# Regrouping the low-rank alpha path of the even mixer: token tiles by block in `alt`, `alow` and `wup`

A Trainium2 kernel in Tile, reviewed for correctness before it was run.

## The reference

~~~python
import math, functools
import jax, jax.numpy as jnp
from jax import lax
import numpy as np
D_MODEL = 1024
BATCH = 1
SEQ = 1024
DEPTH = 2
DEC_BATCH = 8
DEC_SEQ = 4
PAST_LEN = 8192
PAGE_SIZE = 128
N_META = 16
N_EVEN = (DEPTH + 1) // 2
N_ODD = DEPTH // 2
H_A = 4
DK_A = 128
DV_A = 128
H_B = 4
DK_B = 64
DV_B = 128
GLA_RANK = 16
GLA_TAU = 16.0
LA_CHUNK = 32
D_INNER = 2 * D_MODEL
HEAD_P = 64
H_C = D_INNER // HEAD_P
D_STATE = 128
N_GROUPS = 4
D_CONV = 4
CONV_DIM = D_INNER + 2 * N_GROUPS * D_STATE
SSD_CHUNK = 64
D_FF = -(-8 * D_MODEL // (3 * 256)) * 256
EPS = 1e-6
IN_EVEN = 2 * H_A * DK_A + 2 * H_A * DV_A + 2 * H_B * DK_B + 2 * H_B * DV_B + GLA_RANK
OUT_EVEN = H_A * DV_A + H_B * DV_B
IN_ODD = D_INNER + CONV_DIM + H_C
kernel_name = 'hybrid_hgrn2_gla_mamba2_step'
def rmsnorm(x, w):
    xf = x.astype(jnp.float32)
    y = xf * lax.rsqrt(jnp.mean(xf * xf, axis=-1, keepdims=True) + EPS)
    return (y * w.astype(jnp.float32)).astype(x.dtype)
def run_segments(scan_fn, arrays, state, seg_lens):
    outs = []
    start = 0
    for length in seg_lens:
        o, state = scan_fn(*[a[:, start:start + length] for a in arrays], state)
        outs.append(o)
        start += length
    return jnp.concatenate(outs, axis=1), state
def gated_linear_scan(q, k, v, log_f, s0):
    f32 = jnp.float32
    b, t, h, dk = q.shape
    dv = v.shape[-1]
    c = math.gcd(t, LA_CHUNK)
    n = t // c
    qc = q.astype(f32).reshape(b, n, c, h, dk)
    kc = k.astype(f32).reshape(b, n, c, h, dk)
    vc = v.astype(f32).reshape(b, n, c, h, dv)
    cum = jnp.cumsum(log_f.astype(f32).reshape(b, n, c, h, dk), axis=2)
    last = cum[:, :, -1:]
    q_e = qc * jnp.exp(cum)
    k_e = kc * jnp.exp(-cum)
    k_end = kc * jnp.exp(last - cum)
    causal = jnp.tril(jnp.ones((c, c), dtype=bool))
    scores = jnp.where(causal, jnp.einsum('bnihk,bnjhk->bnhij', q_e, k_e), 0.0)
    o_intra = jnp.einsum('bnhij,bnjhv->bnihv', scores, vc)
    u = jnp.einsum('bnjhk,bnjhv->bnhkv', k_end, vc)
    decay = jnp.exp(last[:, :, 0])
    def step(s, inp):
        d_n, u_n = inp
        return d_n[..., None] * s + u_n, s
    s_last, s_start = lax.scan(step, s0.astype(f32), (jnp.moveaxis(decay, 1, 0), jnp.moveaxis(u, 1, 0)))
    s_start = jnp.moveaxis(s_start, 0, 1)
    o_inter = jnp.einsum('bnihk,bnhkv->bnihv', q_e, s_start)
    return (o_intra + o_inter).reshape(b, t, h, dv), s_last
def ssd_scan(x, dt, bm, cm, s0, a_neg):
    f32 = jnp.float32
    b, t, h, p = x.shape
    g, ds = bm.shape[2], bm.shape[3]
    r = h // g
    c = math.gcd(t, SSD_CHUNK)
    n = t // c
    xc = x.astype(f32).reshape(b, n, c, g, r, p)
    dtc = dt.astype(f32).reshape(b, n, c, g, r)
    bc = bm.astype(f32).reshape(b, n, c, g, ds)
    cc = cm.astype(f32).reshape(b, n, c, g, ds)
    cum = jnp.cumsum(dtc * a_neg.reshape(g, r), axis=2)
    cum_t = jnp.moveaxis(cum, 2, -1)
    diff = cum_t[..., :, None] - cum_t[..., None, :]
    causal = jnp.tril(jnp.ones((c, c), dtype=bool))
    decay_ij = jnp.exp(jnp.where(causal, diff, -jnp.inf))
    xdt = xc * dtc[..., None]
    cb = jnp.einsum('bnigs,bnjgs->bngij', cc, bc)
    y_intra = jnp.einsum('bngrij,bnjgrp->bnigrp', cb[:, :, :, None] * decay_ij, xdt)
    decay_end = jnp.exp(cum[:, :, -1:] - cum)
    u = jnp.einsum('bnjgrp,bnjgs->bngrps', xdt * decay_end[..., None], bc)
    chunk_decay = jnp.exp(cum[:, :, -1])
    def step(s, inp):
        d_n, u_n = inp
        return d_n[..., None, None] * s + u_n, s
    s_init = s0.astype(f32).reshape(b, g, r, p, ds)
    s_last, s_start = lax.scan(step, s_init, (jnp.moveaxis(chunk_decay, 1, 0), jnp.moveaxis(u, 1, 0)))
    s_start = jnp.moveaxis(s_start, 0, 1)
    y_inter = jnp.einsum('bnigs,bngrps->bnigrp', cc, s_start) * jnp.exp(cum)[..., None]
    return (y_intra + y_inter).reshape(b, t, h, p), s_last.reshape(b, h, p, ds)
def even_mixer(h, s_hgrn, s_gla, seg, lb, w_in, w_alpha_up, b_alpha, norm_a, norm_b, w_out):
    f32 = jnp.float32
    b, t, _ = h.shape
    wa_k, wa_v, wb_k, wb_v = H_A * DK_A, H_A * DV_A, H_B * DK_B, H_B * DV_B
    sizes = [wa_k, wa_k, wa_v, wa_v, wb_k, wb_k, wb_v, wb_v, GLA_RANK]
    idx = [int(v) for v in np.cumsum(sizes)[:-1]]
    qa, fa, ia, ga, qb, kb, vb, gb, alow = jnp.split(h @ w_in, idx, axis=-1)
    lbh = lb.reshape(H_A, DK_A)
    f_a = lbh + (1.0 - lbh) * jax.nn.sigmoid(fa.astype(f32).reshape(b, t, H_A, DK_A))
    o_a, s_a = run_segments(gated_linear_scan,
                            [qa.reshape(b, t, H_A, DK_A), 1.0 - f_a, ia.reshape(b, t, H_A, DV_A), jnp.log(f_a)],
                            s_hgrn, seg)
    o_a = rmsnorm(o_a, norm_a) * jax.nn.silu(ga.astype(f32).reshape(b, t, H_A, DV_A))
    log_alpha = jax.nn.log_sigmoid((alow @ w_alpha_up + b_alpha).astype(f32)) / GLA_TAU
    o_b, s_b = run_segments(gated_linear_scan,
                            [qb.reshape(b, t, H_B, DK_B) * (DK_B ** -0.5), kb.reshape(b, t, H_B, DK_B),
                             vb.reshape(b, t, H_B, DV_B), log_alpha.reshape(b, t, H_B, DK_B)],
                            s_gla, seg)
    o_b = rmsnorm(o_b, norm_b) * jax.nn.silu(gb.astype(f32).reshape(b, t, H_B, DV_B))
    o = jnp.concatenate([o_a.reshape(b, t, wa_v), o_b.reshape(b, t, wb_v)], axis=-1).astype(h.dtype)
    return o @ w_out, s_a, s_b
def odd_mixer(h, s_ssm, s_conv, seg, w_in, conv_w, conv_b, dt_bias, a_log, d_skip, norm_w, w_out):
    f32 = jnp.float32
    b, t, _ = h.shape
    z, xbc, dt = jnp.split(h @ w_in, [D_INNER, D_INNER + CONV_DIM], axis=-1)
    xpad = jnp.concatenate([s_conv.astype(xbc.dtype), xbc], axis=1)
    new_conv = xpad[:, t:]
    conv = conv_b.astype(f32) + sum(xpad[:, k:k + t].astype(f32) * conv_w[k].astype(f32) for k in range(D_CONV))
    xbc = jax.nn.silu(conv)
    xs, bm, cm = jnp.split(xbc, [D_INNER, D_INNER + N_GROUPS * D_STATE], axis=-1)
    xs = xs.reshape(b, t, H_C, HEAD_P)
    bm = bm.reshape(b, t, N_GROUPS, D_STATE)
    cm = cm.reshape(b, t, N_GROUPS, D_STATE)
    dt = jax.nn.softplus(dt.astype(f32) + dt_bias.astype(f32))
    a_neg = -jnp.exp(a_log.astype(f32))
    y, s_new = run_segments(functools.partial(ssd_scan, a_neg=a_neg), [xs, dt, bm, cm], s_ssm, seg)
    y = y + d_skip.astype(f32)[:, None] * xs
    y = y.reshape(b, t, D_INNER) * jax.nn.silu(z.astype(f32))
    y = rmsnorm(y.reshape(b, t, N_GROUPS, D_INNER // N_GROUPS), norm_w.reshape(N_GROUPS, D_INNER // N_GROUPS))
    return y.reshape(b, t, D_INNER).astype(h.dtype) @ w_out, s_new, new_conv
def swiglu(x, w_gate, w_up, w_down):
    return (jax.nn.silu(x @ w_gate) * (x @ w_up)) @ w_down
def trunk(x, seg, st_hgrn, st_gla, st_ssm, st_conv, lb_all,
          norm_mix_pre, norm_mix_post, norm_ffn_pre, norm_ffn_post,
          ev_w_in, ev_w_alpha_up, ev_b_alpha, ev_norm_a, ev_norm_b, ev_w_out,
          od_w_in, od_conv_w, od_conv_b, od_dt_bias, od_a_log, od_d_skip, od_norm, od_w_out,
          ffn_w_gate, ffn_w_up, ffn_w_down):
    new_hgrn, new_gla, new_ssm, new_conv = [], [], [], []
    for l in range(DEPTH):
        hn = rmsnorm(x, norm_mix_pre[l])
        if l % 2 == 0:
            e = l // 2
            mix, s_a, s_b = even_mixer(hn, st_hgrn[e], st_gla[e], seg, lb_all[l],
                                       ev_w_in[e], ev_w_alpha_up[e], ev_b_alpha[e],
                                       ev_norm_a[e], ev_norm_b[e], ev_w_out[e])
            new_hgrn.append(s_a)
            new_gla.append(s_b)
        else:
            o = l // 2
            mix, s_c, c_c = odd_mixer(hn, st_ssm[o], st_conv[o], seg, od_w_in[o], od_conv_w[o], od_conv_b[o],
                                      od_dt_bias[o], od_a_log[o], od_d_skip[o], od_norm[o], od_w_out[o])
            new_ssm.append(s_c)
            new_conv.append(c_c)
        x = x + rmsnorm(mix.astype(x.dtype), norm_mix_post[l])
        ff = swiglu(rmsnorm(x, norm_ffn_pre[l]), ffn_w_gate[l], ffn_w_up[l], ffn_w_down[l])
        x = x + rmsnorm(ff.astype(x.dtype), norm_ffn_post[l])
    return x, jnp.stack(new_hgrn), jnp.stack(new_gla), jnp.stack(new_ssm), jnp.stack(new_conv)
def setup_inputs(seed: int = 0) -> dict:
    key = jax.random.key(seed)
    ks = jax.random.split(key, 32)
    f32 = jnp.float32
    def nrm(k, shape, scale):
        return jax.random.normal(k, shape, f32) * scale
    def gain(k, shape):
        return 1.0 + 0.05 * jax.random.normal(k, shape, f32)
    dt0 = jnp.exp(jax.random.uniform(ks[21], (N_ODD, H_C), f32, math.log(1e-3), math.log(1e-1)))
    return {
        'x_prompt': nrm(ks[0], (BATCH, SEQ, D_MODEL), 1.0),
        'x_sample': nrm(ks[1], (DEC_BATCH, DEC_SEQ, D_MODEL), 1.0),
        'state_hgrn': nrm(ks[2], (N_EVEN, DEC_BATCH, H_A, DK_A, DV_A), 0.5),
        'state_gla': nrm(ks[3], (N_EVEN, DEC_BATCH, H_B, DK_B, DV_B), 0.5),
        'state_ssm': nrm(ks[4], (N_ODD, DEC_BATCH, H_C, HEAD_P, D_STATE), 0.5),
        'state_conv': nrm(ks[5], (N_ODD, DEC_BATCH, D_CONV - 1, CONV_DIM), 1.0),
        'meta_tokens': nrm(ks[6], (N_META, D_MODEL), 1.0),
        'hgrn_gamma': nrm(ks[7], (DEPTH + 1, H_A * DK_A), 0.5),
        'norm_mix_pre': gain(ks[8], (DEPTH, D_MODEL)),
        'norm_mix_post': gain(ks[9], (DEPTH, D_MODEL)),
        'norm_ffn_pre': gain(ks[10], (DEPTH, D_MODEL)),
        'norm_ffn_post': gain(ks[11], (DEPTH, D_MODEL)),
        'ev_w_in': nrm(ks[12], (N_EVEN, D_MODEL, IN_EVEN), D_MODEL ** -0.5),
        'ev_w_alpha_up': nrm(ks[13], (N_EVEN, GLA_RANK, H_B * DK_B), GLA_RANK ** -0.5),
        'ev_b_alpha': nrm(ks[14], (N_EVEN, H_B * DK_B), 0.1),
        'ev_norm_a': gain(ks[15], (N_EVEN, DV_A)),
        'ev_norm_b': gain(ks[16], (N_EVEN, DV_B)),
        'ev_w_out': nrm(ks[17], (N_EVEN, OUT_EVEN, D_MODEL), OUT_EVEN ** -0.5),
        'od_w_in': nrm(ks[18], (N_ODD, D_MODEL, IN_ODD), D_MODEL ** -0.5),
        'od_conv_w': nrm(ks[19], (N_ODD, D_CONV, CONV_DIM), D_CONV ** -0.5),
        'od_conv_b': nrm(ks[20], (N_ODD, CONV_DIM), 0.02),
        'od_dt_bias': dt0 + jnp.log(-jnp.expm1(-dt0)),
        'od_a_log': jnp.log(jax.random.uniform(ks[22], (N_ODD, H_C), f32, 1.0, 16.0)),
        'od_d_skip': gain(ks[23], (N_ODD, H_C)),
        'od_norm': gain(ks[24], (N_ODD, D_INNER)),
        'od_w_out': nrm(ks[25], (N_ODD, D_INNER, D_MODEL), D_INNER ** -0.5),
        'ffn_w_gate': nrm(ks[26], (DEPTH, D_MODEL, D_FF), D_MODEL ** -0.5),
        'ffn_w_up': nrm(ks[27], (DEPTH, D_MODEL, D_FF), D_MODEL ** -0.5),
        'ffn_w_down': nrm(ks[28], (DEPTH, D_FF, D_MODEL), D_FF ** -0.5),
    }
def reference(x_prompt, x_sample, state_hgrn, state_gla, state_ssm, state_conv, meta_tokens, hgrn_gamma,
              norm_mix_pre, norm_mix_post, norm_ffn_pre, norm_ffn_post,
              ev_w_in, ev_w_alpha_up, ev_b_alpha, ev_norm_a, ev_norm_b, ev_w_out,
              od_w_in, od_conv_w, od_conv_b, od_dt_bias, od_a_log, od_d_skip, od_norm, od_w_out,
              ffn_w_gate, ffn_w_up, ffn_w_down):
    f32 = jnp.float32
    lb_all = jnp.cumsum(jax.nn.softmax(hgrn_gamma.astype(f32), axis=0), axis=0)
    w = (norm_mix_pre, norm_mix_post, norm_ffn_pre, norm_ffn_post,
         ev_w_in, ev_w_alpha_up, ev_b_alpha, ev_norm_a, ev_norm_b, ev_w_out,
         od_w_in, od_conv_w, od_conv_b, od_dt_bias, od_a_log, od_d_skip, od_norm, od_w_out,
         ffn_w_gate, ffn_w_up, ffn_w_down)
    bp, sp = x_prompt.shape[0], x_prompt.shape[1]
    meta = jnp.broadcast_to(meta_tokens.astype(x_prompt.dtype)[None], (bp, N_META, D_MODEL))
    xp = jnp.concatenate([meta, x_prompt], axis=1)
    z_hgrn = jnp.zeros((N_EVEN, bp, H_A, DK_A, DV_A), f32)
    z_gla = jnp.zeros((N_EVEN, bp, H_B, DK_B, DV_B), f32)
    z_ssm = jnp.zeros((N_ODD, bp, H_C, HEAD_P, D_STATE), f32)
    z_conv = jnp.zeros((N_ODD, bp, D_CONV - 1, CONV_DIM), x_prompt.dtype)
    yp, hgrn_p, gla_p, ssm_p, conv_p = trunk(xp, (N_META, sp), z_hgrn, z_gla, z_ssm, z_conv, lb_all, *w)
    ys, hgrn_s, gla_s, ssm_s, conv_s = trunk(x_sample, (x_sample.shape[1],), state_hgrn, state_gla,
                                             state_ssm, state_conv, lb_all, *w)
    return (yp[:, N_META:], ys, hgrn_p, gla_p, ssm_p, conv_p, hgrn_s, gla_s, ssm_s, conv_s)
_drawn_inputs = setup_inputs
def setup_inputs(seed=0):
    import zlib
    import numpy as np
    out = dict(_drawn_inputs(seed))
    spreads = {}
    factors = {}
    for name, (base, spread) in spreads.items():
        noise = np.random.default_rng([zlib.crc32(name.encode()), seed]).standard_normal(out[name].shape)
        drawn = base * np.exp(spread * noise) if base else spread * noise
        out[name] = __import__('jax').numpy.asarray(drawn.astype(out[name].dtype))
    for name, factor in factors.items():
        out[name] = (out[name] * factor).astype(out[name].dtype)
    return out
~~~

## The kernel before

This version failed with a data race:

~~~text
PsumBankConflict: PSUM bank conflict (core 0): PE WRITE(ps_2555) and the earlier PE WRITE(ps_2555) both use PSUM bank 2, partitions 0-31, and nothing orders them: the earlier instruction is PE instruction #1356 and engine PE is only synchronized with PE instructions through #1352. PSUM collision: two Tensor Engine matmuls from different row tiles (stationary operands at SBUF partitions 0 and 32, tiling mode 32x128) write the same PSUM bank quadrant (partitions 0-127 and 0-127) without ordering. The PE array runs different row tiles of one tiling mode concurrently; on trn2 this is NRT error 1004 (PSUM_COLLISION) at 4 or more fp32 columns per matmul and silently wrong sums at 1-2 columns. Order the two with a semaphore wait, or put them on different banks. (neuron-cc's scheduler fences such pairs, in a pass concourse does not run; Tile serializes the accesses to each PSUM bank.)
Prior Instruction I-2556 :  PE Matmult wait:S[Activation_49]>=295 out=[dt.float32@ps_2555_set:[[512, 128], [1, 48]]] in=[dt.float32@alow_2538_set:[[1072, 32], [1, 48]], dt.float32@wup_149_set:[[256, 32], [1, 128]]] start_tensor_calc=True stop_tensor_calc=True tile_size=(32, 128) tile_position=(0, 0) 
Current Instruction I-2557 :  PE Matmult out=[dt.float32@ps_2555_set+48:[[512, 128], [1, 128]]] in=[dt.float32@alow_2538_set+34304:[[1072, 32], [1, 128]], dt.float32@wup_149_set+8192:[[256, 32], [1, 128]]] start_tensor_calc=True stop_tensor_calc=True tile_size=(32, 128) tile_position=(32, 0) 
~~~

Parts that the change does not touch are left out, as marked.

~~~python
from contextlib import ExitStack
import numpy as np
import concourse.bass as bass
import concourse.bacc as bacc
import concourse.tile as tile
from concourse import mybir
from concourse.bass_utils import run_bass_kernel_spmd
F32 = mybir.dt.float32
F32R = mybir.dt.float32r
AF = mybir.ActivationFunctionType
ALU = mybir.AluOpType
PSUM = bass.MemoryType.PSUM
DRAM = bass.MemoryType.DRAM
P = 128
T = 1072
KD = 8
BLKS = ((0, 304), (304, 384), (688, 384))
EPS = 1e-6
EXPMAX = 4.0e18
SAMPLES = {t: (t - 1,) for t in range(1, 9)}
STRIPS = 29
STRIP = 1072
VA = 264
VT = ((0, 1, 2), (3, 4, 5), (6, 7, 8))
class Weights:
# ... lines 26 to 32 left out
    def _load(self):
        c = self.core
        src = self.seq[self.rpos]
        r = c.raw_p.tile([P, 4 * VA], F32, tag="raw", name="raw")[:, :src.shape[-1]]
# ... lines 37 to 39 left out
    def pump(self, limit):
        c = self.core
        while self.done < len(self.seq) and self.done - self.pos < limit and len(c.free) >= 2 + self.reserve:
# ... lines 43 to 46 left out
            w = r.shape[-1]
            c.nc.scalar.activation(out=hi.t[:, :w], in_=r, func=AF.Copy)
            c.nc.vector.tensor_tensor(out=lo.t[:, :w], in0=r, in1=hi.t[:, :w].bitcast(F32), op=ALU.subtract)
            self.ready[self.done] = (hi, lo)
# ... lines 51 to 67 left out
class Strip:
    def __init__(self, core, i, dt, name):
        self.i = i
        self.t = core.arena.tile([P, STRIP], dt, tag=f"s{i}", name=name)
class Core:
    def __init__(self, ctx, tc, I, O):
        self.tc, self.nc = tc, tc.nc
        self.I, self.O = I, O
        E = ctx.enter_context
        self.const = E(tc.tile_pool(name="const", bufs=1))
        self.arena = E(tc.tile_pool(name="arena", bufs=1))
        self.raw_p = E(tc.tile_pool(name="rawp", bufs=2))
        self.tmp_p = E(tc.tile_pool(name="tmp", bufs=10))
        self.ev = E(tc.tile_pool(name="ev", bufs=2))
        self.ps_p = E(tc.tile_pool(name="ps", bufs=1, space=PSUM))
        self.dram = E(tc.tile_pool(name="dram", bufs=1, space=DRAM))
        self.free = list(range(STRIPS))
        self.xh = self.const.tile([P, KD, T], F32R, name="xh")
        self.xl = self.const.tile([P, KD, T], F32R, name="xl")
        self.ones = self.const.tile([P, P], F32, name="ones")
        self.nc.gpsimd.memset(self.ones, 1.0 / 1024)
        self.eps = self.const.tile([P, 2], F32, name="eps")
        self.nc.gpsimd.memset(self.eps[:, 0:1], EPS)
        self.nc.gpsimd.memset(self.eps[:, 1:2], 4 * EPS)
        self.oh = self.dram.tile([P, 16, T], F32, name="oh")
        self.ol = self.dram.tile([P, 16, T], F32, name="ol")
        self.psn = self.rsn = 0
    def constants(self):
        self.nw = self.load_const("nw", [P, 8, KD])
        self.ident = self.load_const("ident", [P, P])
        self.mask_c = self.load_const("mask_c", [P, P], mybir.dt.int32)
        self.mask_f = self.load_const("mask_f", [P, P], mybir.dt.int32)
        self.mask_s = self.load_const("mask_s", [48, 48], mybir.dt.int32)
        self.onehot = self.load_const("onehot", [96, 8])
    def load_const(self, name, shape, dt=F32):
        t = self.const.tile(shape, dt, name="c_" + name)
# ... lines 104 to 113 left out
    def tmp(self, n=384, dt=F32):
        t = self.tmp_p.tile([P, 384], dt, tag="t", name="t")
        return t[:, :n]
    def ps(self, n=512):
# ... lines 118 to 120 left out
        return self.ps_p.tile([P, 512], F32, tag=tag, name="ps")[:, :n]
    nps = 8
    tables = False
    def mm3(self, out, w, x, first, last):
        nc = self.nc
        (wh, wl), (xh, xl) = w, x
        nc.tensor.matmul(out, lhsT=wh, rhs=xh, start=first, stop=False)
        nc.tensor.matmul(out, lhsT=wl, rhs=xh, start=False, stop=False)
        nc.tensor.matmul(out, lhsT=wh, rhs=xl, start=False, stop=last)
    def proj(self, unit, b):
        c0, n = BLKS[b]
        ps = self.ps(n)
        hi, lo = unit
        for k in range(KD):
            s = slice(k * P, (k + 1) * P)
            self.mm3(ps, (hi.t[:, s], lo.t[:, s]),
                     (self.xh[:, k, c0:c0 + n], self.xl[:, k, c0:c0 + n]), k == 0, k == KD - 1)
        return ps
    def split(self, src, hi, lo):
        self.nc.scalar.activation(out=hi, in_=src, func=AF.Copy)
        self.nc.vector.tensor_tensor(out=lo, in0=src, in1=hi.bitcast(F32), op=ALU.subtract)
    def rstd(self, ss, n, inv=None, eps=EPS):
        nc = self.nc
        self.rsn = 1 - self.rsn
        mean = self.bank(("kt", "sc")[self.rsn])[:, :n]
        mm = nc.tensor.matmul(mean, lhsT=self.ones if inv is None else inv, rhs=ss, start=True, stop=True)
        if self.tables:
            self.lnexp(mm)
# ... lines 149 to 156 left out
    def lnexp(self, after=None):
# ... lines 158 to 160 left out
        else:
            self.tc.add_manual_dep(p.ins, after.ins.name, mybir.DependencyInfo(
# ... lines 163 to 214 left out
    def kblock(self, units, src, acc, b, first):
        nc = self.nc
        c0, n = BLKS[b]
        for m0 in range(0, KD, KBW):
            ms = range(m0, m0 + KBW)
            pss = [self.ps(n) for m in ms]
            for i, (hi, lo) in enumerate(units):
                for m, ps in zip(ms, pss):
                    s = slice(m * P, (m + 1) * P)
                    self.mm3(ps, (hi.t[:, s], lo.t[:, s]),
                             (src[2 * i].t[:, c0:c0 + n], src[2 * i + 1].t[:, c0:c0 + n]),
                             i == 0, i == len(units) - 1)
            for m, ps in zip(ms, pss):
                a = acc[m].t[:, c0:c0 + n]
                if first:
                    nc.scalar.activation(out=a, in_=ps, func=AF.Copy)
                else:
                    nc.vector.tensor_tensor(out=a, in0=a, in1=ps, op=ALU.add)
                yield
    def ffn(self, W, side, order=(0, 1, 2)):
        self.tables = True
        acc = None
        for g, m in enumerate(FFG):
# ... lines 238 to 280 left out
    def sigmoid(self, ps, n):
        nc = self.nc
        s = self.tmp(n)
        nc.scalar.activation(out=s, in_=ps, func=AF.Exp, scale=-1.0)
        nc.vector.tensor_scalar(out=s, in0=s, scalar1=EXPMAX, scalar2=None, op0=ALU.min)
        nc.scalar.activation(out=s, in_=s, func=AF.Ln, bias=1.0)
        nc.scalar.activation(out=s, in_=s, func=AF.Exp, scale=-1.0)
        return s
    def stack(self, dst, src, lo):
        nc = self.nc
        hi = 96 - 32 * lo
        nc.scalar.activation(out=dst[0:32], in_=src[0:32], func=AF.Copy)
        nc.scalar.activation(out=dst[hi:hi + 32], in_=src[0:32], func=AF.Copy)
        nc.vector.tensor_tensor(out=dst[32 * lo:32 * lo + 32], in0=src[0:32], in1=dst[0:32].bitcast(F32), op=ALU.subtract)
    def even_setup(self):
        nc, I = self.nc, self.I
        self.rm = self.strip(F32, "rm")
        nc.sync.dma_start(out=self.rm.t, in_=I["rm_even"])
        self.small = self.ev.tile
        gam = self.ev.tile([P, 3, 4], F32, name="gam", bufs=1)
        nc.sync.dma_start(out=gam, in_=I["gam"])
        mx = self.ev.tile([P, 4], F32, name="gmx", bufs=1)
        nc.vector.tensor_tensor(out=mx, in0=gam[:, 0, :], in1=gam[:, 1, :], op=ALU.max)
        nc.vector.tensor_tensor(out=mx, in0=mx, in1=gam[:, 2, :], op=ALU.max)
        nc.vector.tensor_tensor(out=gam, in0=gam, in1=mx.unsqueeze(1).to_broadcast([P, 3, 4]), op=ALU.subtract)
        nc.scalar.activation(out=gam, in_=gam, func=AF.Exp)
        sm = self.ev.tile([P, 4], F32, name="gsm", bufs=1)
        nc.vector.tensor_tensor(out=sm, in0=gam[:, 0, :], in1=gam[:, 1, :], op=ALU.add)
        nc.vector.tensor_tensor(out=sm, in0=sm, in1=gam[:, 2, :], op=ALU.add)
        nc.vector.reciprocal(out=sm, in_=sm)
        self.lb = self.ev.tile([P, 4], F32, name="lb", bufs=1)
        self.oml = self.ev.tile([P, 4], F32, name="oml", bufs=1)
        nc.vector.tensor_tensor(out=self.lb, in0=gam[:, 0, :], in1=sm, op=ALU.mult)
        nc.vector.tensor_scalar(out=self.oml, in0=self.lb, scalar1=-1.0, scalar2=1.0, op0=ALU.mult, op1=ALU.add)
        self.balpha = self.ev.tile([P, 2], F32, name="balpha", bufs=1)
        nc.sync.dma_start(out=self.balpha, in_=I["balpha"])
        self.wup = self.ev.tile([P, 256], F32, name="wup", bufs=1)
        nc.sync.dma_start(out=self.wup, in_=I["wup"])
        self.hnorm = self.ev.tile([P, 2], F32, name="hnorm", bufs=1)
        nc.sync.dma_start(out=self.hnorm, in_=I["hnorm"])
        self.inv128 = self.ev.tile([P, P], F32, name="inv128", bufs=1)
        nc.gpsimd.memset(self.inv128, 1.0 / 128)
        self.m0 = self.ev.tile([48, 2, 48], F32, name="m0", bufs=1)
        nc.gpsimd.memset(self.m0, 0.0)
        self.alt = self.ev.tile([P, 9 * 32], F32, name="alt", bufs=1)
        nc.gpsimd.memset(self.alt, 0.0)
        self.mi = self.ki = self.si = 0
    def scan_setup(self):
        self.mring = self.strip(F32, "mring")
        self.nc.gpsimd.memset(self.mring.t[:, :1024], 0.0)
        self.wa = self.strip(F32, "wa")
        self.wc = self.strip(F32, "wc")
        self.kvs = [self.strip(F32R, "kvs") for _ in range(2)]
    def even_units(self):
        I = self.I
        u = lambda n, a, b: [I[n][j] for j in range(a, b)]
        s = u("ev_f", 0, 2) + u("ev_v", 0, 2) + u("ev_q", 0, 2)
        s += u("ev_f", 2, 4) + u("ev_v", 2, 4) + u("ev_q", 2, 4)
        s += u("ev_g", 0, 2) + u("ev_kb", 0, 1) + u("ev_vb", 0, 2) + u("ev_qb", 0, 1)
        s += u("ev_g", 2, 4) + u("ev_kb", 1, 2) + u("ev_vb", 2, 4) + u("ev_qb", 1, 2)
        s += u("ev_gb", 0, 4) + u("ev_out", 0, 8)
        return s
    def new_pair(self, i):
# ... lines 344 to 348 left out
        pr.d1 = self.ev.tile([P, pr.nk, 17], F32, name="d1")
        pr.d2 = self.ev.tile([P, pr.nk, 17], F32, name="d2")
        pr.es = self.ev.tile([P, pr.nk, 17], F32, name="es")
        pr.ess = self.ev.tile([P, pr.nk, 8], F32, name="ess", bufs=4)
# ... lines 353 to 355 left out
    def decay(self, pr, i, b):
        nc = self.nc
        c0, n = BLKS[b]
        E = pr.E[i].t[:, c0:c0 + n]
# ... lines 360 to 375 left out
        K = pr.K[i].t[:, c0:c0 + n]
        if pr.gla:
            nc.scalar.activation(out=K, in_=E, func=AF.Exp, scale=-pr.scale)
        else:
            t = self.tmp(n)
            nc.scalar.activation(out=t, in_=E, func=AF.Exp, scale=-1.0)
            nc.vector.tensor_tensor(out=K, in0=K, in1=t, op=ALU.mult)
        nc.scalar.activation(out=E, in_=E, func=AF.Exp, scale=pr.scale)
    def ev_f(self, pr, i, b, ps):
        nc = self.nc
        c0, n = BLKS[b]
        if b == 0:
            pr.E.append(self.strip(F32, "E"))
            pr.K.append(self.strip(F32, "K"))
            pr.q.append(pr.E[i])
        h = 2 * pr.i + i
        E, K = pr.E[i].t[:, c0:c0 + n], pr.K[i].t[:, c0:c0 + n]
        f = self.sigmoid(ps, n)
        nc.vector.tensor_scalar(out=f, in0=f, scalar1=self.oml[:, h:h + 1], scalar2=self.lb[:, h:h + 1],
                                op0=ALU.mult, op1=ALU.add)
        nc.vector.tensor_scalar(out=K, in0=f, scalar1=-1.0, scalar2=1.0, op0=ALU.mult, op1=ALU.add)
        nc.scalar.activation(out=E, in_=f, func=AF.Ln)
        self.decay(pr, i, b)
    def ev_alow(self):
        nc = self.nc
        al = self.strip(F32, "alow")
        for i in range(3):
            w = min(4, 9 - 4 * i) * 32
            bk = self.bank(("a0", "a1", "o")[i])
            nc.tensor.transpose(bk[:w, :P], self.alt[:, P * i:P * i + w], self.ident)
            nc.scalar.activation(out=al.t[:w, P * i:P * i + P], in_=bk[:w, :P], func=AF.Copy)
        self.alow = al
    def ev_alpha(self, pr, b):
        nc = self.nc
        c0, n = BLKS[b]
        if b == 0:
            pr.E.append(self.strip(F32, "E"))
            pr.K.append(self.strip(F32, "K"))
        j = pr.i - 2
        ps = self.ps(n)
        for t in VT[b]:
            o, w = self.tile_cols(t)
            r = slice(32 * (t % 4), 32 * (t % 4) + 32)
            nc.tensor.matmul(ps[:, o - c0:o - c0 + w], lhsT=self.wup[r, j * P:(j + 1) * P],
                             rhs=self.alow.t[r, P * (t // 4):P * (t // 4) + w], start=True, stop=True)
        u, a = self.tmp(n), self.tmp(n)
        nc.vector.tensor_scalar(out=u, in0=ps, scalar1=self.balpha[:, j:j + 1], scalar2=None, op0=ALU.add)
        nc.vector.scalar_tensor_tensor(out=a, in0=u, scalar=-1.0, in1=u, op0=ALU.mult, op1=ALU.min)
        nc.scalar.activation(out=a, in_=a, func=AF.Exp)
        nc.scalar.activation(out=a, in_=a, func=AF.Ln, bias=1.0)
        nc.vector.scalar_tensor_tensor(out=pr.E[0].t[:, c0:c0 + n], in0=u, scalar=0.0, in1=a,
                                       op0=ALU.min, op1=ALU.subtract)
        self.decay(pr, 0, b)
    def ev_k(self, pr, b, ps):
        c0, n = BLKS[b]
        K = pr.K[0].t[:, c0:c0 + n]
        self.nc.vector.tensor_tensor(out=K, in0=ps, in1=K, op=ALU.mult)
    def ev_q(self, pr, i, b, ps):
        nc = self.nc
        c0, n = BLKS[b]
        if not pr.gla:
            E = pr.E[i].t[:, c0:c0 + n]
            nc.vector.tensor_tensor(out=E, in0=ps, in1=E, op=ALU.mult)
            return
        if b == 0:
            pr.q = [self.strip(F32, "q0"), self.strip(F32, "q1")]
            nc.gpsimd.memset(pr.q[0].t[64:], 0.0)
            nc.gpsimd.memset(pr.q[1].t[:64], 0.0)
        for e in range(2):
            r = slice(64 * e, 64 * e + 64)
            nc.vector.scalar_tensor_tensor(out=pr.q[e].t[r, c0:c0 + n], in0=ps[r], scalar=0.125,
                                           in1=pr.E[0].t[r, c0:c0 + n], op0=ALU.mult, op1=ALU.mult)
    def proj_v(self, pr, units, b):
        nc = self.nc
        if b == 0:
            pr.v = [self.strip(F32, "v") for _ in range(3)]
        n = 256 if pr.gla else VA
        for t in VT[b]:
            c0 = 0 if t == 0 else 48 + P * (t - 1)
            ps = self.ps(n)
            for k in range(KD):
                hi, lo = units[k // 4]
                s = slice((k % 4) * n, (k % 4) * n + n)
                xh, xl = self.xh[:, k, c0:c0 + P], self.xl[:, k, c0:c0 + P]
                nc.tensor.matmul(ps, lhsT=xh, rhs=hi.t[:, s], start=k == 0, stop=False)
                nc.tensor.matmul(ps, lhsT=xh, rhs=lo.t[:, s], start=False, stop=False)
                nc.tensor.matmul(ps, lhsT=xl, rhs=hi.t[:, s], start=False, stop=k == KD - 1)
            nc.scalar.activation(out=self.vt(pr, t), in_=ps[:, :256], func=AF.Copy)
            if not pr.gla:
                o = 32 * t + 8 * pr.i
                nc.scalar.activation(out=self.alt[:, o:o + 8], in_=ps[:, 256:], func=AF.Copy)
            yield
    def vt(self, pr, t):
        return pr.v[t // 4].t[:, (t % 4) * 256:(t % 4) * 256 + 256]
    def bank(self, tag):
        return self.ps_p.tile([P, 512], F32, tag=tag, name="b_" + tag)
    def rstd_small(self, ss, n, inv):
        nc = self.nc
        v = self.ev.tile([P, n], F32, name="rs_v")
        r = self.ev.tile([P, n], F32, name="rs_r")
        u = self.ev.tile([P, n], F32, name="rs_u")
        nc.vector.tensor_scalar(out=v, in0=ss, scalar1=inv, scalar2=EPS, op0=ALU.mult, op1=ALU.add)
        nc.scalar.activation(out=r, in_=v, func=AF.Ln)
        nc.scalar.activation(out=r, in_=r, func=AF.Exp, scale=-0.5)
        nc.vector.tensor_tensor(out=u, in0=r, in1=r, op=ALU.mult)
        nc.vector.tensor_tensor(out=u, in0=u, in1=v, op=ALU.mult)
        nc.vector.tensor_scalar(out=u, in0=u, scalar1=-0.5, scalar2=1.5, op0=ALU.mult, op1=ALU.add)
        nc.vector.tensor_tensor(out=r, in0=u, in1=r, op=ALU.mult)
        return r
    def gscan(self, pr):
        nc, I, O = self.nc, self.I, self.O
        nk, q, K = pr.nk, pr.q, pr.K
        kx = lambda e: min(e, nk - 1)
        st_in, st_out, pr_out = (("gl_in", "gl_s", "gl_p") if pr.gla else ("hg_in", "hg_s", "hg_p"))
        f0 = (pr.i - 2) if pr.gla else 2 * pr.i
        v0 = self.vt(pr, 0)
        kTs, Ms, Ss, obs = {}, {}, {}, {}
        def rows(e, kT):
            if pr.gla:
                return slice(64 * e, 64 * e + 64), kT[:, 64 * e:64 * e + 64]
            return slice(0, P), kT[:, e * P:(e + 1) * P]
        def keys(t):
            c0, w = self.tile_cols(t)
            kT = self.kslot()
            b = self.bank("kt")
            for i in range(nk):
                nc.tensor.transpose(b[:w, i * P:(i + 1) * P], K[i].t[:, c0:c0 + w], self.ident)
            nc.scalar.activation(out=kT[:w, :nk * P], in_=b[:w, :nk * P], func=AF.Copy)
            return kT
        def meta():
# ... lines 506 to 510 left out
            S = self.sslot(nk)
            for e in range(2):
                r0, kk = rows(e, kT)
                cm = bm[r0, kx(e) * P:(kx(e) + 1) * P]
                nc.tensor.matmul(cm, lhsT=kk[32:48], rhs=v0[32:48, e * P:(e + 1) * P], start=True, stop=True)
            nc.vector.tensor_tensor(out=S, in0=bm[:, :nk * P].rearrange("p (i d) -> p i d", i=nk),
                                    in1=pr.es[:, :, 0:1].to_broadcast([P, nk, P]), op=ALU.mult)
            Ss[0] = [S]
        def samples():
# ... lines 520 to 524 left out
            for e in range(2):
                nc.tensor.matmul(b[:48, e * 48:(e + 1) * 48], lhsT=K[kx(e)].t[:, :48], rhs=q[e].t[:, :48],
                                 start=True, stop=True)
            nc.vector.copy_predicated(out=self.m0, mask=self.mask_s.unsqueeze(1).to_broadcast([48, 2, 48]),
                                      data=b[:48, :96].rearrange("p (e i) -> p e i", e=2))
            yield
            bo = self.bank("o")
            for e in range(2):
                o = bo[:, e * 48:(e + 1) * 48]
                nc.tensor.matmul(o, lhsT=v0[:48, e * P:(e + 1) * P], rhs=self.m0[:, e, :], start=True, stop=False,
                                 skip_group_check=True)
                for s in range(8):
                    nc.tensor.matmul(o[:, 4 * s:4 * s + 4], lhsT=st[kx(e)].t[:, s * P:(s + 1) * P],
                                     rhs=q[e].t[:, 4 * s:4 * s + 4], start=False, stop=s == 7, skip_group_check=True)
            sq = self.tmp(96)
            nc.scalar.activation(out=sq, in_=bo[:, :96], func=AF.Square)
# ... lines 541 to 547 left out
        def score(t):
            c0, w = self.tile_cols(t)
            cs = slice(c0, c0 + P)
            kTs[t] = keys(t)
            b = self.bank("sc")
            for e in range(2):
                nc.tensor.matmul(b[:, e * P:(e + 1) * P], lhsT=K[kx(e)].t[:, cs], rhs=q[e].t[:, cs], start=True, stop=True)
            M = self.mring.t[:, self.mi * 256:self.mi * 256 + 256].rearrange("p (e i) -> p e i", e=2)
            self.mi = (self.mi + 1) % 4
# ... lines 557 to 559 left out
        def states(t):
            kT, vt = kTs.pop(t), self.vt(pr, t)
            A = []
            for c in range(2):
                ba = self.bank(f"a{c}")
                A.append(ba)
                r = slice(64 * c, 64 * c + 64)
                for e in range(2):
                    o = ba[64 * e:64 * e + 64, :P] if pr.gla else ba[:, e * P:(e + 1) * P]
                    nc.tensor.matmul(o, lhsT=rows(e, kT)[1][r], rhs=vt[r, e * P:(e + 1) * P], start=True, stop=True)
            S = Ss[t - 1][-1]
            Ss[t] = [S]
            for c in range(2):
# ... lines 573 to 576 left out
                S = Sn
                Ss[t].append(S)
        def outs(t):
# ... lines 580 to 582 left out
            for e in range(2):
                nc.tensor.matmul(bo[:, e * P:(e + 1) * P], lhsT=M[:, e, :], rhs=vt[:, e * P:(e + 1) * P], start=True,
                                 stop=False, skip_group_check=True)
                for c in range(2):
                    nc.tensor.matmul(bo[64 * c:64 * c + 64, e * P:(e + 1) * P],
                                     lhsT=q[e].t[:, c0 + 64 * c:c0 + 64 * c + 64], rhs=Ss[t][c][:, kx(e), :],
                                     start=False, stop=True, skip_group_check=True)
            ss = self.ev.tile([P, 2], F32, name="oss")
            ob = self.oslot()
# ... lines 592 to 598 left out
        def back(t):
# ... lines 600 to 602 left out
            for e in range(2):
                nc.tensor.transpose(b[:, e * P:(e + 1) * P], ob[:, e, :], self.ident)
            for e in range(2):
                nc.scalar.activation(out=q[e].t[:, c0:c0 + P], in_=b[:, e * P:(e + 1) * P], func=AF.Copy)
        meta()
        score(1)
# ... lines 609 to 633 left out
    def even_samples(self, prs):
# ... lines 635 to 637 left out
        for pr in prs:
            st_in, st_out = ("gl_in", "gl_s") if pr.gla else ("hg_in", "hg_s")
            ks, vs = self.kst(pr)
            for e in range(2):
                f = pr.i - 2 if pr.gla else 2 * pr.i + e
                i = 0 if pr.gla else e
                r0 = slice(64 * e, 64 * e + 64) if pr.gla else slice(0, P)
                if e == 0 or not pr.gla:
                    nc.sync.dma_start(out=st.t[:, :1024], in_=I[st_in][:, f])
# ... lines 647 to 650 left out
                for half in range(2):
                    ba = self.ps(512)
                    nc.tensor.matmul(ba, lhsT=ks[:96, i * P:(i + 1) * P], rhs=vm.t[:96, half * 512:half * 512 + 512],
                                     start=True, stop=True)
                    s_ = st.t[r0, half * 512:half * 512 + 512]
                    nc.vector.tensor_tensor(out=s_, in0=s_, in1=ba[r0], op=ALU.add)
# ... lines 657 to 687 left out
    def even(self, W, side):
        D = self.D
# ... lines 690 to 758 left out
        for b in range(3):
            self.ev_alpha(pr, b)
        self.drop(self.alow)
        yield from simple(lambda b, ps: self.ev_k(pr, b, ps))
        yield from v_only(pr)
# ... lines 764 to 786 left out
        for b in range(3):
            c0, n = BLKS[b]
            for m in range(KD):
                ps = self.proj(us[m], b)
                self.nc.scalar.activation(out=acc[m].t[:, c0:c0 + n], in_=ps, func=AF.Copy)
                yield
            side(b, acc)
# ... lines 794 to 798 left out
    def odd_units(self):
        I = self.I
# ... lines 801 to 807 left out
    def odd_setup(self):
        nc, I = self.nc, self.I
        od = self.ev.tile
        def load(name, shape):
            t = od(shape, F32, name="o_" + name, bufs=1)
            nc.sync.dma_start(out=t, in_=I[name])
            return t
# ... lines 815 to 821 left out
        nc.vector.tensor_scalar(out=self.aneg, in0=self.aneg, scalar1=-1.0, scalar2=None, op0=ALU.mult)
        self.inv512 = od([P, P], F32, name="inv512", bufs=1)
        nc.gpsimd.memset(self.inv512, 1.0 / 512)
        self.m0o = od([48, 48], F32, name="m0o", bufs=1)
        nc.gpsimd.memset(self.m0o, 0.0)
        self.cum_d = self.dram.tile([32, T], F32, name="cum_d")
# ... lines 828 to 834 left out
    def dt_in(self, b, ps):
# ... lines 836 to 840 left out
        x = self.dts.t[:96, :384]
        r = slice(32 * b, 32 * b + 32)
        for o, i, w in ((0, 0, 48), (128, 48, 256)) if b == 0 else ((0, 0, n),):
            nc.scalar.activation(out=x[r, o:o + w], in_=ps[r, i:i + w], func=AF.Identity, bias=self.dtb[r])
        if b < 2:
            return
        u, s, q, p = [self.tmp()[:96] for _ in range(4)]
        nc.vector.scalar_tensor_tensor(out=u, in0=x, scalar=-1.0, in1=x, op0=ALU.mult, op1=ALU.min)
        nc.scalar.activation(out=u, in_=u, func=AF.Exp)
        nc.vector.tensor_scalar(out=s, in0=u, scalar1=2.0, scalar2=None, op0=ALU.add)
# ... lines 851 to 879 left out
    def conv_in(self, gr, j, b, ps):
        nc = self.nc
        c0, n = BLKS[b]
        if b == 0:
# ... lines 884 to 890 left out
            nc.scalar.activation(out=win[:, :, 3:7], in_=ps[:, :32].rearrange("p (s k) -> p s k", s=8), func=AF.Copy)
            nc.scalar.activation(out=cv.t[:, 3:3 + n - 32], in_=ps[:, 32:], func=AF.Copy)
            return
        cv, win = gr.cv[j], gr.win[j]
        nc.scalar.activation(out=cv.t[:, c0 - 29:c0 - 29 + n], in_=ps, func=AF.Copy)
        if b < 2:
            return
# ... lines 898 to 933 left out
    def sscan(self, gr):
        nc, I, O = self.nc, self.I, self.O
        g = gr.g
        X, Bm, Cm = gr.X[:4], gr.X[4], gr.X[5]
        hs = slice(8 * g, 8 * g + 8)
        st = {}
        t0 = self.t0s.t
# ... lines 941 to 943 left out
        S = [None]
        def prep(t):
            c0, w = self.tile_cols(t)
            cs = slice(c0, c0 + w)
            self.cbi = (self.cbi + 1) % 3
            M = self.cbs[self.cbi].t[:, :8 * w].rearrange("p (h i) -> p h i", h=8)
            nc.sync.dma_start(out=M, in_=self.cum_d[hs, cs].unsqueeze(0).to_broadcast([P, 8, w]))
            bx = self.bank("kt")
            for p in range(4):
                nc.tensor.transpose(bx[:w, p * P:(p + 1) * P], X[p].t[:, cs], self.ident)
            wk = self.wks[t % 2].t
            x = wk[:, :512]
# ... lines 956 to 960 left out
            bc = self.bank("sc")
            nc.tensor.transpose(bc[:w, :P], Bm.t[:, cs], self.ident)
            nc.tensor.matmul(bc[:w, P:P + w], lhsT=Bm.t[:, cs], rhs=Cm.t[:, cs], start=True, stop=True)
            self.ci = (self.ci + 1) % 2
            BT = self.cbr.t[:, 256 + P * self.ci:384 + P * self.ci] if t else BT0
            nc.scalar.activation(out=BT[:w], in_=bc[:w, :P], func=AF.Copy)
            cbm = self.cbr.t[:, P * self.ci:P * self.ci + P] if t else self.m0o
            nc.vector.copy_predicated(out=cbm, mask=self.mask_f if t else self.mask_s, data=bc[:w, P:P + w])
            ns = 1 if t else 8
            cd = self.ev.tile([P, 8, ns], F32, name=f"cd{ns}", bufs=2 if t else 4)
            if t == 0:
                gr.cd = cd
            if t:
                E = v4(self.ek.t[:, (t % 2) * 512:(t % 2) * 512 + 512], w)
                for e in range(2):
                    r = slice(64 * e, 64 * e + 64)
                    nc.scalar.activation(out=E[r], in_=M.rearrange("p (q e) i -> p q e i", e=2)[r, :, e], func=AF.Exp)
                nc.scalar.activation(out=cd, in_=M[:, :, w - 1:w], func=AF.Exp)
            else:
                E = v4(E0, 32)
                for e in range(2):
                    r = slice(64 * e, 64 * e + 64)
                    nc.scalar.activation(out=E[r], in_=M.rearrange("p (q e) i -> p q e i", e=2)[r, :, e, :32], func=AF.Exp)
                nc.scalar.activation(out=cd, in_=M[:, :, 3:32:4], func=AF.Exp)
# ... lines 985 to 990 left out
        def intra(t, w):
# ... lines 992 to 994 left out
            for h in range(8):
                r = slice(64 * (h % 2), 64 * (h % 2) + 64)
                nc.tensor.matmul(yi[r, h // 2], lhsT=x[:w, h * 64:h * 64 + 64], rhs=M[:w, h], start=True, stop=True)
            return yi
        def first():
# ... lines 1000 to 1003 left out
            bu = self.bank("o")
            nc.tensor.matmul(bu, lhsT=BT[32:48], rhs=xde[32:48], start=True, stop=True)
            S[0] = self.st2.t[:, :512]
            nc.scalar.activation(out=S[0], in_=bu, func=AF.Copy)
            yi = intra(0, 48)
            for p in range(4):
# ... lines 1010 to 1012 left out
        def sample(s):
            E = st[0][5]
# ... lines 1015 to 1018 left out
            for p in range(4):
                nc.tensor.matmul(yx[:, p], lhsT=S0[:, p * P:(p + 1) * P], rhs=Cm.t[:, 4 * s:4 * s + 4], start=True, stop=True)
            nc.vector.tensor_tensor(out=v4(y0, 32)[:, :, 4 * s:4 * s + 4], in0=yx, in1=E[:, :, 4 * s:4 * s + 4], op=ALU.mult)
            if s == 7:
                for p in range(4):
                    nc.vector.tensor_tensor(out=X[p].t[:, :32], in0=X[p].t[:, :32], in1=v4(y0, 32)[:, p], op=ALU.add)
        def body(t):
            c0, w = self.tile_cols(t)
            cs = slice(c0, c0 + w)
            M, x, xde, BT, cd, E = st[t]
            bi = self.bank("a1")
            yx = v4(bi, w)
            for p in range(4):
                nc.tensor.matmul(yx[:, p], lhsT=S[0][:, p * P:(p + 1) * P], rhs=Cm.t[:, cs], start=True, stop=True)
            bu = self.bank("o")
            nc.tensor.matmul(bu, lhsT=BT, rhs=xde, start=True, stop=True)
            yi = intra(t, w)
            Sn = self.st2.t[:, (t % 2) * 512:(t % 2) * 512 + 512]
# ... lines 1037 to 1063 left out
    def odd_samples(self, grs):
# ... lines 1065 to 1067 left out
        for gr in grs:
            g = gr.g
            bs, xs = self.bst(g)
            for s in range(8):
# ... lines 1072 to 1078 left out
                bu = self.ps(512)
                nc.tensor.matmul(bu, lhsT=bs[:96], rhs=xm[:96], start=True, stop=True)
                nc.vector.tensor_tensor(out=S0, in0=S0, in1=bu, op=ALU.add)
                nc.sync.dma_start(out=O["ss_s"][:, s, 512 * g:512 * g + 512], in_=S0)
                yield
        self.drop(sp, *self.bxs)
    def sgate(self, gr):
        nc = self.nc
        g, X = gr.g, gr.X[:4]
        Z = [s.t for s in (self.wks[1], self.cbs[2], self.cbs[1], self.spx)]
# ... lines 1089 to 1119 left out
    def odd(self, W, side):
        D = self.D
        self.tables = True
        self.nps = NPS
        W.reserve = 4
        self.odd_setup()
        self.z_d = self.dram.tile([P, 16, T], F32, name="z_d")
# ... lines 1127 to 1170 left out
        def first_half(m, b, ps):
            c0, n = BLKS[b]
            self.nc.scalar.activation(out=acc[m].t[:, c0:c0 + n], in_=ps, func=AF.Copy)
        for m in range(KD - 3):
            acc.append(self.strip(F32, f"acc{m}"))
# ... lines 1176 to 1205 left out
    def ffn_units(self, l):
        I = self.I
# ... lines 1208 to 1215 left out
OP = 0
LAST = (1, 2, 0)
KBW = 4
FFG = (3, 1) + (2,) * 9
ODD0 = 5
NPS = 8
START = 6
RATE = [1.0, 0.8, 1.5, 1.5, 1.5, 7.0, 6.0, 0.4, 2.0]
class Driver:
# ... lines 1225 to 1248 left out
    def need(self, key):
        if any(s[3] == key for s in self.sides):
            while True:
                s = self.sides.pop(0)
                for _ in s[0]:
# ... lines 1254 to 1258 left out
            for _ in s[0]:
                pass
        self.sides = []
def cols(w):
    k, n = w.shape
    return np.ascontiguousarray(w.reshape(8, P, n // P, P).transpose(2, 1, 0, 3).reshape(n // P, P, 1024))
def vcols(w, n):
    return np.ascontiguousarray(w.reshape(2, 4, P, -1, n).transpose(3, 0, 2, 1, 4).reshape(-1, P, 4 * n))
def fm(v):
    v = np.asarray(v)
    return np.ascontiguousarray(np.moveaxis(v.reshape(v.shape[:-1] + (-1, P)), -1, 0))
def layout(i):
    i = {k: np.asarray(v) for k, v in i.items()}
    x = np.concatenate([i["x_sample"].reshape(32, 1024), i["meta_tokens"], i["x_prompt"][0]], 0)
    o = {}
    o["xT"] = np.ascontiguousarray(x.T.reshape(KD, P, T).transpose(1, 0, 2))
    o["nw"] = np.ascontiguousarray(np.stack(
        [fm(i[n][l]) for l in range(2) for n in ("norm_mix_pre", "norm_mix_post", "norm_ffn_pre", "norm_ffn_post")], 1))
    w = i["ev_w_in"][0]
    o["ev_q"], o["ev_f"], o["ev_v"], o["ev_g"] = cols(w[:, :512]), cols(w[:, 512:1024]), vcols(np.concatenate([w[:, a:b] for j in range(2) for a, b in (
        (1024 + 256 * j, 1280 + 256 * j), (3584 + 8 * j, 3592 + 8 * j))], 1), VA), cols(w[:, 1536:2048])
    o["ev_qb"], o["ev_kb"], o["ev_vb"], o["ev_gb"] = cols(w[:, 2048:2304]), cols(w[:, 2304:2560]), vcols(w[:, 2560:3072], 256), cols(w[:, 3072:3584])
    o["ev_out"] = cols(i["ev_w_out"][0])
    w = i["ev_w_alpha_up"][0]
    o["wup"] = np.tile(np.concatenate([w, np.zeros_like(w)]), (4, 1))
    o["balpha"] = fm(i["ev_b_alpha"][0])
    o["gam"] = fm(i["hgrn_gamma"])
    o["hnorm"] = np.ascontiguousarray(np.stack([i["ev_norm_a"][0], i["ev_norm_b"][0]], 1))
    o["hg_in"] = np.ascontiguousarray(i["state_hgrn"][0].transpose(2, 1, 0, 3).reshape(P, 4, 1024))
    o["gl_in"] = np.ascontiguousarray(i["state_gla"][0].reshape(8, 2, P, P).transpose(2, 1, 0, 3).reshape(P, 2, 1024))
    w = i["od_w_in"][0]
    o["od_z"], o["od_x"], o["od_dt"] = cols(w[:, :2048]), cols(w[:, 2048:5120]), cols(np.tile(w[:, 5120:], (1, 4)))
    o["od_out"] = np.stack([cols(i["od_w_out"][0][h * 1024:(h + 1) * 1024]) for h in range(2)])
    o["convw"] = np.ascontiguousarray(np.concatenate([fm(i["od_conv_w"][0]), fm(i["od_conv_b"][0])[:, None]], 1).transpose(0, 2, 1))
    o["cv_in"] = np.ascontiguousarray(fm(i["state_conv"][0]).transpose(0, 3, 1, 2).reshape(P, 24, 24))
    o["ss_in"] = np.ascontiguousarray(i["state_ssm"][0].reshape(8, 2048, P).transpose(2, 0, 1))
    o["dtb"] = np.tile(i["od_dt_bias"][0], 3)[:, None]
    o["alog"] = np.tile(i["od_a_log"][0], 3)[:, None]
    o["dskip"] = fm(np.repeat(i["od_d_skip"][0], 64))
    o["odn"] = fm(i["od_norm"][0])
    for l in range(2):
        o[f"wg{l}"], o[f"wu{l}"] = cols(i["ffn_w_gate"][l]), cols(i["ffn_w_up"][l])
        o[f"wd{l}"] = np.ascontiguousarray(i["ffn_w_down"][l].reshape(-1, P, 1024))
    o["ident"] = np.eye(P, dtype=np.float32)
    t = np.arange(P)
    causal = t[:, None] <= t[None, :]
    o["mask_c"] = (causal & (t[:, None] // 64 == t[None, :] // 64)).astype(np.int32)
    o["mask_f"] = causal.astype(np.int32)
    seg = np.where(t < 32, t // 4, 8)[:48]
    o["mask_s"] = (causal[:48, :48] & (seg[:, None] == seg[None, :])).astype(np.int32)
    o["onehot"] = np.tile(seg[:32, None] == np.arange(8), (3, 1)).astype(np.float32)
# ... lines 1310 to 1312 left out
    o["rm_even"] = np.tile(r, (P, 1))
# ... lines 1314 to 1318 left out
OUTS = dict(y=(P, KD, T), hg_p=(P, 4, P), gl_p=(P, 2, P), ss_p=(P, 2048), cv_p=(P, 24, 3),
# ... lines 1320 to 1330 left out
BACC = dict(dynamic_dma_scratch_size=1024)
def build(tc, I, O):
    nc = tc.nc
    with ExitStack() as ctx:
        c = Core(ctx, tc, I, O)
        W = Weights(c, c.even_units() + c.ffn_units(0) + c.odd_units() + c.ffn_units(1))
        D = c.D = Driver()
        x1, x2, x3 = [c.dram.tile([P, KD, T], F32, name=f"x{j}") for j in (1, 2, 3)]
# ... lines 1339 to 1373 left out
        D.run(c.odd(W, boundary(5, x2, x3)))
        D.run(c.ffn(W, boundary(7, x3, O["y"], True), LAST))
        D.drain()
def kernel(**inputs):
    arrays = layout(inputs)
    nc = bacc.Bacc("TRN2", target_bir_lowering=False, num_devices=1, **BACC)
    I = {n: nc.dram_tensor("in_" + n, a.shape, mybir.dt.from_np(a.dtype), kind="ExternalInput").ap()
         for n, a in arrays.items()}
    O = {n: nc.dram_tensor("out_" + n, s, F32, kind="ExternalOutput").ap() for n, s in OUTS.items()}
# ... lines 1383 to 1387 left out
~~~

## The change

The sixteen low-rank gate columns ride along with the HGRN value projection, are gathered in `alt`, transposed once, and multiplied by the alpha up-projection from 32-row slices. The new layout puts the three token tiles of one block on one 32-row group, so all matmuls that fill a block's PSUM tile come from the same row tile of the PE array. Three groups of 32 rows are enough, so `wup` shrinks to 96 rows and each transpose handles 96 columns.

~~~diff
--- before.py
+++ after.py
@@ -313,9 +313,9 @@
         nc.vector.tensor_tensor(out=self.lb, in0=gam[:, 0, :], in1=sm, op=ALU.mult)
         nc.vector.tensor_scalar(out=self.oml, in0=self.lb, scalar1=-1.0, scalar2=1.0, op0=ALU.mult, op1=ALU.add)
         self.balpha = self.ev.tile([P, 2], F32, name="balpha", bufs=1)
         nc.sync.dma_start(out=self.balpha, in_=I["balpha"])
-        self.wup = self.ev.tile([P, 256], F32, name="wup", bufs=1)
+        self.wup = self.ev.tile([96, 256], F32, name="wup", bufs=1)
         nc.sync.dma_start(out=self.wup, in_=I["wup"])
         self.hnorm = self.ev.tile([P, 2], F32, name="hnorm", bufs=1)
         nc.sync.dma_start(out=self.hnorm, in_=I["hnorm"])
         self.inv128 = self.ev.tile([P, P], F32, name="inv128", bufs=1)
@@ -399,12 +399,11 @@
     def ev_alow(self):
         nc = self.nc
         al = self.strip(F32, "alow")
         for i in range(3):
-            w = min(4, 9 - 4 * i) * 32
             bk = self.bank(("a0", "a1", "o")[i])
-            nc.tensor.transpose(bk[:w, :P], self.alt[:, P * i:P * i + w], self.ident)
-            nc.scalar.activation(out=al.t[:w, P * i:P * i + P], in_=bk[:w, :P], func=AF.Copy)
+            nc.tensor.transpose(bk[:96, :P], self.alt[:, 96 * i:96 * i + 96], self.ident)
+            nc.scalar.activation(out=al.t[:96, P * i:P * i + P], in_=bk[:96, :P], func=AF.Copy)
         self.alow = al
     def ev_alpha(self, pr, b):
         nc = self.nc
         c0, n = BLKS[b]
@@ -414,11 +413,11 @@
         j = pr.i - 2
         ps = self.ps(n)
         for t in VT[b]:
             o, w = self.tile_cols(t)
-            r = slice(32 * (t % 4), 32 * (t % 4) + 32)
+            r = slice(32 * b, 32 * b + 32)
             nc.tensor.matmul(ps[:, o - c0:o - c0 + w], lhsT=self.wup[r, j * P:(j + 1) * P],
-                             rhs=self.alow.t[r, P * (t // 4):P * (t // 4) + w], start=True, stop=True)
+                             rhs=self.alow.t[r, P * (t % 3):P * (t % 3) + w], start=True, stop=True)
         u, a = self.tmp(n), self.tmp(n)
         nc.vector.tensor_scalar(out=u, in0=ps, scalar1=self.balpha[:, j:j + 1], scalar2=None, op0=ALU.add)
         nc.vector.scalar_tensor_tensor(out=a, in0=u, scalar=-1.0, in1=u, op0=ALU.mult, op1=ALU.min)
         nc.scalar.activation(out=a, in_=a, func=AF.Exp)
@@ -461,9 +460,9 @@
                 nc.tensor.matmul(ps, lhsT=xh, rhs=lo.t[:, s], start=False, stop=False)
                 nc.tensor.matmul(ps, lhsT=xl, rhs=hi.t[:, s], start=False, stop=k == KD - 1)
             nc.scalar.activation(out=self.vt(pr, t), in_=ps[:, :256], func=AF.Copy)
             if not pr.gla:
-                o = 32 * t + 8 * pr.i
+                o = 96 * (t % 3) + 32 * b + 8 * pr.i
                 nc.scalar.activation(out=self.alt[:, o:o + 8], in_=ps[:, 256:], func=AF.Copy)
             yield
     def vt(self, pr, t):
         return pr.v[t // 4].t[:, (t % 4) * 256:(t % 4) * 256 + 256]
@@ -1279,9 +1278,9 @@
         (1024 + 256 * j, 1280 + 256 * j), (3584 + 8 * j, 3592 + 8 * j))], 1), VA), cols(w[:, 1536:2048])
     o["ev_qb"], o["ev_kb"], o["ev_vb"], o["ev_gb"] = cols(w[:, 2048:2304]), cols(w[:, 2304:2560]), vcols(w[:, 2560:3072], 256), cols(w[:, 3072:3584])
     o["ev_out"] = cols(i["ev_w_out"][0])
     w = i["ev_w_alpha_up"][0]
-    o["wup"] = np.tile(np.concatenate([w, np.zeros_like(w)]), (4, 1))
+    o["wup"] = np.tile(np.concatenate([w, np.zeros_like(w)]), (3, 1))
     o["balpha"] = fm(i["ev_b_alpha"][0])
     o["gam"] = fm(i["hgrn_gamma"])
     o["hnorm"] = np.ascontiguousarray(np.stack([i["ev_norm_a"][0], i["ev_norm_b"][0]], 1))
     o["hg_in"] = np.ascontiguousarray(i["state_hgrn"][0].transpose(2, 1, 0, 3).reshape(P, 4, 1024))
~~~

## The check

The check is the build for the chip, then a run in the instruction-level simulator with its race detector on. The run must end, and the outputs must be finite and agree with the reference within bounds. The ways it can end:

A. it passes
B. a data race: two accesses to the same memory (SBUF, PSUM or DRAM) that nothing orders, a PSUM bank conflict among them
C. a semaphore race: a wait that different increments can meet, or an increment or clear that is not ordered with a wait and can change what the wait sees
D. deadlock or hang: instructions wait on each other for ever, whether the build finds the cycle, the simulator stops, or the run times out
E. NaN or inf turns up in an output or on the way
F. wrong values: finite, but they differ from the reference by more than the check allows
G. a read of memory that was never written or still holds another tile's data, or an access out of bounds
H. the build refuses the kernel: no space, an operand or instruction that the hardware rules do not allow, or a check of the builder such as low-precision accumulation
I. the chip stops the program with an error

## The review, before the run

**PSUM bank of `ev_alpha`, the place that failed.** One `ps = self.ps(n)` receives three matmuls. The row slice is now `r = slice(32 * b, 32 * b + 32)`, which depends only on the block. All three use tile position (32·b, 0) and go in order through one row tile.

Blocks 0, 1 and 2 use row tiles 0, 32 and 64, each in its own `ps` tile. If a bank comes round again, its new tile's first write waits for the release of the old one. That release includes the DVE read `in0=ps`, which itself waits for the old matmuls, so PE is ordered behind them.

Each matmul has `start=True` on disjoint columns. Clearing written bits over the bank does no harm, because nothing accumulates there.

**Index agreement.** The writer uses `o = 96 * (t % 3) + 32 * b + 8 * pr.i`, and `VT[b]` is (3b, 3b+1, 3b+2). Tile 5 (b=1) of pair 1 goes to 192+32+8 = 232..239. The largest end is 192+64+8+8 = 272, within the 288 columns of `alt`.

Transpose i takes `alt[:, 96 * i:96 * i + 96]`, so row 32·b+r of its output is rank r of tile 3b+i. It is stored at `al.t[:96, P * i:P * i + P]`. The reader takes rows 32·b and columns `P * (t % 3)`. For tile 5 that is rows 32..63 and columns 256..383, which matches the writer. In `proj_v`, `b` is the parameter and nothing in the loop shadows it.

**Token columns.** Block 0 fills 0..48, 48..176 and 176..304, which is n=304. The other blocks fill three times 128. Tile 0 projects 128 tokens and uses the first 48, matching `tile_cols`.

**Uninitialised reads.** `alt` is cleared whole by `nc.gpsimd.memset(self.alt, 0.0)`, so columns 16..31 of each group transpose to zeros. Rows 96..127 of the `alow` strip are never written, and the highest row read is 95. The ACT copy reads exactly the `bk[:96, :P]` that the transpose wrote.

**`wup`.** The host builds `np.tile(..., (3, 1))` of a (32, 256) array, giving (96, 256). The tile is `[96, 256]`, so the DMA shapes agree. Both operands start at partition 0, 32 or 64; position 96 is no longer used.

**Build rules.** A transpose with 96 output partitions needs the full 128-column tile. Sizes off the 32/64/128 grid already occur: `b[:w, ...]` with w=48 as output, and `ks[:96, ...]` as contraction. The matmul position at row 64 was in the old version, which built and reached the simulator.

**Slots.** `ev_alow` still takes one tile each of `a0`, `a1` and `o`, in the same order. The dependency shape is unchanged apart from which `alt` columns each transpose needs and which column groups of `alow` each block's matmuls read. The old third transpose already needed tile 8 of both pairs, so no new cycle arises.

**Other partial-row matmuls in view.**
- `states` gives each row half its own bank, `self.bank(f"a{c}")`.
- `meta` uses rows 32..47 for both e, so one row tile.
- `first` has a single matmul from row 32 in its bank.
- `outs` contracts over all 128 rows and varies only the output half.
- `intra` varies the output half, with the contraction always starting at row 0.

None puts two row tiles in one bank. The Trainium skill's PSUM page describes the collision as one between row tiles of one mode in one bank, and permits different column tiles.

**Numerics.** The transpose is fp32 and moves values only. The alpha product adds 16 zero terms. The f32r three-term projection is unchanged.

**Least trust.** The old run stopped at PE instruction #1356, so the GLA scans and everything after them were not shown to run in this lineage. Some of that code is left out, including `dt_in` and the call sites of `ev_alow`. A second row-tile conflict there is the main remaining risk.

A 0.89, B 0.04, C 0.005, D 0.01, E 0.005, F 0.025, G 0.01, H 0.01, I 0.005

Forecast: A

## The result

The version passed the check.

## Why

The earlier run decides the fault. Its message names two matmuls into one `ps` tile. The first is 48 columns wide at `tile_position=(0, 0)`; the second is 128 columns wide at `tile_position=(32, 0)`, starting 48 columns on. In block 0 these are tiles 0 and 1, because the old slice was `32 * (t % 4)`. The conflict depended on which row tile of the array each matmul came from. Their output columns were disjoint and did not help.

**One row tile per bank.** The new slice is `r = slice(32 * b, 32 * b + 32)`. Within one call of `ev_alpha`, `b` is fixed and `ps` is taken once, so its three matmuls share a row tile. Blocks 0, 1 and 2 use row tiles 0, 32 and 64, each with its own `ps`. When a bank returns, the new tile's first write follows the release of the old tile, including the DVE read `in0=ps`. Had the row slice become `32 * (t % 3)`, the same pair in block 0 would again have come from rows 0 and 32 (not run).

**Writer and reader agree.** `proj_v` writes at `96 * (t % 3) + 32 * b + 8 * pr.i`. Transpose i takes `96 * i:96 * i + 96`, so tile 3b+i lands on rows 32·b onward, in column group i. The reader uses those rows and `P * (t % 3)`. For tile 3 (b=1, t%3=0), pair 0 writes `alt` columns 32..39. Transpose 0 moves them to rows 32..39, columns 0..127, and the matmul reads rows 32..63 of those columns.

Had the writer kept `32 * t`, tile 1 would have been at column 32, where the reader expects tile 3. The result would have been finite wrong values (not run).

**Bounds and written bytes.** The third transpose ends at column 288, the width of `alt`. `memset(self.alt, 0.0)` covers the sixteen padding columns of every 32. The ACT copy writes 96 rows of `alow` and the highest row read is 95. Keeping a fourth row group in the reader, with `wup` kept at 128 rows, would have read rows of `alow` that nothing fills (not run).

**Weights.** `np.tile(..., (3, 1))` gives 96 rows for a `[96, 256]` tile. Each copy is sixteen weight rows over sixteen zero rows, so any of the three slices gives the same product. Changing only one of host array and tile would have left the DMA with unequal shapes (not run).

**The rest of the program.** The old run ended in the alpha path, so it proved nothing about instructions after it. The new run ended with outputs within bounds, which covers the GLA scans, the odd mixer and both feed-forward parts under the race detector. A design already present keeps row tiles apart there: `states` takes `self.bank(f"a{c}")` for each 64-row half.

**Not settled.** The pass does not say how close the outputs lie to their bounds. How `self.ps` picks a bank is in lines left out, so the ordering on bank reuse rests on the pool's rules and on the pass. Whether keeping four row groups, with one bank per row tile, would also have passed was not run.

## On a chip

The failed run's message and the Trainium skill's "PSUM — Partial Sum Buffer" page both say that trn2 does not order different row tiles writing one bank, and the change removes the pair that was reported. Nothing shown tells how closely the simulator follows the chip's F32R matmuls or its `Exp` and `Ln` tables, so the numeric margin on a chip is open; the skill's "ScalarE: Activation LUTs" page gives a measured `exp` error of up to 165 ULP.

## The review in hindsight

The forecast was right, and the deciding step was reading the conflict as one of row tiles: "The row slice is now `r = slice(32 * b, 32 * b + 32)`, which depends only on the block." It then followed tile 5 from the writer through the transpose to the reader, which checked the index agreement with numbers. It also went through five other functions in view for a second conflict of the same kind. Its list leaves out `samples`, where the `v0[:48]` product shares a bank with products over all partitions, and the 96-row products of `even_samples` and `odd_samples`; all of these start at row 0. That was the right search, since a run that stops at its first fault says nothing about later code.

One small slip: "The old run stopped at PE instruction #1356". In the message that number belongs to the earlier of the two matmuls, and the run stopped at the one that conflicted with it. The conclusion drawn, that later code was unproven, still stands. The remaining doubt it named, a second row-tile conflict in code left out, was closed only by the pass.

## What to carry to other kernels

When several matmuls with short contractions fill one PSUM bank, list the start partition of each stationary operand: different row tiles of one tiling mode may not write the same bank quadrants unordered, even at disjoint columns. The failed run's message names two remedies, a semaphore wait between the two matmuls or different banks; this change instead grouped the data so that one bank is filled from one row tile. When such a regrouping moves data, carry several tiles' indices through the writer, the transpose, the reader and the host layout, because a disagreement among them can give finite wrong values. One tile may agree by chance: here tiles 0, 4 and 8 have the same `alt` columns under the old and the new formula. After a run that stopped at its first conflict, look for the same pattern in all later code.
